# A change to a kernel

A Trainium2 kernel in raw Bass. Each change is traced through the code before it is run; then its result is given, and at the end why.

## The inputs

From the reference program:

~~~python
D_MODEL = 1024
BATCH = 1
SEQ = 512
DEPTH = 2
DEC_BATCH = 8
DEC_SEQ = 16
PAST_LEN = 256
CHUNK = 64
N_EVEN = (DEPTH + 1) // 2
N_ODD = DEPTH // 2
RMS_EPS = 1e-6
LN_EPS = 1e-5
CONF_DIM = 512
CONF_WIDTH = 31
SSD_HEADS = 8
SSD_HEAD_DIM = 64
SSD_DIM = SSD_HEADS * SSD_HEAD_DIM
SSD_STATE = 128
SSD_GROUPS = 2
SSD_CONV = 4
SSD_XBC = SSD_DIM + 2 * SSD_GROUPS * SSD_STATE
SSD_CHUNK = CHUNK
EV_PROJ = 2 * CONF_DIM + SSD_DIM + SSD_XBC + SSD_HEADS
EV_MIX = CONF_DIM + SSD_DIM
SC_DIM = 512
SC_WIDTH = 3
FOX_HEADS = 8
FOX_HEAD_DIM = 64
FOX_DIM = FOX_HEADS * FOX_HEAD_DIM
Q_BLOCK = 128
OD_PROJ = 3 * SC_DIM + 3 * FOX_DIM + FOX_HEADS
OD_MIX = SC_DIM + FOX_DIM
MEM_TOKENS = 256
MEM_HEADS = 4
MEM_HEAD_DIM = 128
MEM_DIM = MEM_HEADS * MEM_HEAD_DIM
FFN_DIM = -(-8 * D_MODEL // (3 * 256)) * 256
kernel_name = 'hybrid_stream_encoder_step'
~~~

The reference program's inputs, by name, type and shape:

~~~text
x_prompt: float32 [1, 512, 1024]
x_sample: float32 [8, 16, 1024]
state_conf_conv: float32 [1, 8, 30, 512]
state_ssd_conv: float32 [1, 8, 3, 1024]
state_ssd: float32 [1, 8, 8, 64, 128]
state_sconv: float32 [1, 8, 2, 512]
cache_fox_k: float32 [1, 8, 256, 8, 64]
cache_fox_v: float32 [1, 8, 256, 8, 64]
cache_fox_logf: float32 [1, 8, 256, 8]
cache_mem_k: float32 [2, 8, 256, 4, 128]
cache_mem_v: float32 [2, 8, 256, 4, 128]
mem_prompt: float32 [1, 256, 1024]
norm_mix_g: float32 [2, 1024]
norm_cross_g: float32 [2, 1024]
norm_mem_g: float32 [2, 1024]
norm_ffn_g: float32 [2, 1024]
ev_w_in: float32 [1, 1024, 2568]
ev_w_out: float32 [1, 1024, 1024]
conf_dw_w: float32 [1, 31, 512]
conf_dw_b: float32 [1, 512]
conf_ln_g: float32 [1, 512]
conf_ln_b: float32 [1, 512]
ssd_conv_w: float32 [1, 4, 1024]
ssd_conv_b: float32 [1, 1024]
ssd_dt_bias: float32 [1, 8]
ssd_a_log: float32 [1, 8]
ssd_d: float32 [1, 8]
ssd_norm_g: float32 [1, 512]
od_w_in: float32 [1, 1024, 3080]
od_w_out: float32 [1, 1024, 1024]
sconv_w: float32 [1, 3, 512]
fox_q_norm_g: float32 [1, 64]
fox_k_norm_g: float32 [1, 64]
fox_f_bias: float32 [1, 8]
xa_wq: float32 [2, 1024, 512]
xa_wk: float32 [2, 1024, 512]
xa_wv: float32 [2, 1024, 512]
xa_wo: float32 [2, 512, 1024]
xa_q_norm_g: float32 [2, 128]
xa_k_norm_g: float32 [2, 128]
ffn_w1: float32 [2, 1024, 2816]
ffn_w3: float32 [2, 1024, 2816]
ffn_w2: float32 [2, 2816, 1024]
~~~

## The kernel

This version passes the check below. Parts that the changes do not touch are left out, as marked.

~~~python
from contextlib import ExitStack
import numpy as np
import concourse.bass as bass
from concourse import mybir
F32 = mybir.dt.float32
F32R = mybir.dt.float32r
BF16 = mybir.dt.bfloat16
ALU = mybir.AluOpType
ACT = mybir.ActivationFunctionType
AX_X = mybir.AxisListType.X
P = 128
D = 1024
KD = D // P
SEQ, REQ, STEP = 512, 8, 16
NS = REQ * STEP
T = SEQ + NS
# ... lines 17 to 19 left out
PASSES = (4, 5, 5, 4, 4)
# ... lines 21 to 26 left out
HD = 64
MH, MT = 4, 256
# ... lines 29 to 40 left out
LAYERS = 2
# ... lines 42 to 65 left out
TILE0 = {k: v[0] for k, v in TILE.items() if k != "_"}
# ... lines 67 to 109 left out
USES = []
for _p, _n in enumerate(PASSES):
    USES += [("up", PASS0[_p] + _f, _s) for _f in range(_n) for _s in range(2)] + [("down", _p, _j) for _j in range(KD)]
USE = {_u: _i for _i, _u in enumerate(USES)}
# ... lines 114 to 130 left out
    _chunks("mv" + l, 2, WCH, lambda i: ("tile", TILE0["mv" + l] + 2))
# ... lines 132 to 152 left out
FQK = [0, 4, 1, 5, 2, 6, 3, 7]
FOX = [("prompt", j, qt) for j in range(NH // 2) for qt in reversed(range(4))]
for _p, _at in enumerate((5, 8, 12, 15)):
    FOX.insert(_at, ("run", _p, 0))
NFOX = len(FOX)
# ... lines 158 to 161 left out
KPAIR = PAST + STEP
def fox_width(it):
    return (FOX[it][2] + 1) * P if FOX[it][0] == "prompt" else KPAIR
NX = 10
# ... lines 166 to 169 left out
def build(nc, dram):
    ctx = ExitStack()
    with ctx:
        def sb(name, shape):
            return ctx.enter_context(nc.sbuf_tensor(name, shape, F32))
        def sem(name):
            return ctx.enter_context(nc.semaphore(name))
# ... lines 177 to 183 left out
        def pr(name, i=0, rows=P):
            o = PAR[name][0] + i
            return par[0:rows, o:o + 1]
        x = sb("resid", [P, KD, T])
        with nc.sbuf_tensor("ring_split", [P, RING, WCH], F32R) as ring_r:
# ... lines 189 to 192 left out
        with nc.sbuf_tensor("rstd_split", [P, 2, T], F32R) as rstd_r:
# ... lines 194 to 196 left out
        mkT = sb("mkT", [P, LAYERS, MH, MT])
        mem_rtok = sb("mem_rtok", [P, 2])
        mv = sb("mv", [P, LAYERS, 2, 512])
        small = sb("small", [P, 8])
# ... lines 201 to 203 left out
        stats = sb("stats", [P, 2, 8])
# ... lines 205 to 209 left out
        with nc.sbuf_tensor("front", [P, KD * T + ARENA], F32) as front:
# ... lines 211 to 216 left out
        WS_AT = GS_AT + 2 * GK * T
        END_AT = WS_AT + 4 * KD * P
# ... lines 219 to 223 left out
        def overlay(name, at, *shape):
            with ExitStack() as over:
                if at:
                    over.enter_context(nc.sbuf_tensor(name + "_room", [P, at], F32))
                return over.enter_context(nc.sbuf_tensor(name, [P, *shape], F32R))
        forget = overlay("forget", END_AT, SEQ)
        run_forget = overlay("run_forget", WS_AT, REQ // 2, KPAIR)
# ... lines 231 to 243 left out
        with nc.sbuf_tensor("front_r", [P, KD * T + ARENA], F32R) as front_r:
# ... lines 245 to 247 left out
        hs = ctx.enter_context(nc.sbuf_tensor("h_split", [P, 2, KD, T], F32R))
        ctx.enter_context(nc.sbuf_tensor("rows_room", [P, GS_AT - 2 * KD * T], F32R))
# ... lines 250 to 300 left out
        cacc = r(4, T)
        cgu = Region(r.at)(4, SC_ROW)
        r = Region(FQK_AT - KD * T)
        fqk = r(8, T)
# ... lines 305 to 319 left out
        finv = Region(END_AT + SEQ - KD * T)(REQ // 2, 2)
# ... lines 321 to 351 left out
        od_hi = [od_rows_r[:, (4 + k) * T:(5 + k) * T] for k in range(4)] + [fox_hi[:, j, :] for j in range(4)]
# ... lines 353 to 365 left out
            return src, ev_w[:, i % 2], lo
        def odout_piece(i):
            at = (CHUNK["odout"] + i // 2) % RING
            src, lo = (w[:, at, :].rearrange("p (k n) -> p k n", k=KD)[:, :, i % 2 * P:(i % 2 + 1) * P]
                       for w in (ring, ring_r))
            return src, od_w[:, i % 2], lo
        gate = [work[:, 2, :], work[:, 3, :]]
        p1, u2, u3, p5 = (work[:, i, b * (T // 2):(b + 1) * (T // 2)] for i in range(2) for b in range(2))
# ... lines 374 to 380 stand in the diff
        xPT = wf[:, 3 * 512:5 * 512].rearrange("p (b k m) -> p b k m", b=2, k=4)
        assert 5 * 512 <= 4 * T
        w7 = ws.rearrange("p s a c -> p (s a c)").rearrange("p (q a k n) -> p q a k n", q=4, a=2, k=4)
        wsum = [a.rearrange("p a b -> p (a b)")[:, 512 * i:512 * i + 512].rearrange("p (k n) -> p k n", k=4)
                for a in (mkT[:, 0], mv[:, 0]) for i in range(2)]
        G = [ctx.enter_context(nc.psum_tensor(f"G{i}", [P, 1024], F32)) for i in range(2)]
        S = ctx.enter_context(nc.psum_tensor("S", [P, 2, 512], F32))
        Q = ctx.enter_context(nc.psum_tensor("Q", [P, 2, 512], F32))
        QF = Q[:, :, :].rearrange("p a b -> p (a b)")
        HT = T // 2
        GF = [G[i][:, 512 - HT:512 + HT] for i in range(2)]
        fox_S = [S, G[0][:, :].rearrange("p (e m) -> p e m", e=2)]
        scan_X, scan_Y, scan_O, scan_S = G[0][:, 0:512], G[0][:, 512:1024], G[1][:, 0:512], G[1][:, 512:1024]
# ... lines 394 to 397 left out
        FT, FB = [], []
        for l in range(LAYERS):
            e = TILE0[f"wo{l}"] % 2
            FT.append([GF[e], SF, GF[1 - e], QFF])
            FB.append([[a[:, 0:HT], a[:, 512:512 + HT]] for a in
                       (G[e][:, :], S[:, :, :].rearrange("p a b -> p (a b)"), G[1 - e][:, :], QF)])
# ... lines 404 to 408 left out
        od_rows_hi, od_rows, od_high, od_split = map(sem, ("od_rows_hi", "od_rows", "od_high", "od_split"))
# ... lines 410 to 451 left out
        fox_done, fox_neg, fox_exp, fox_norm = map(sem, ("fox_done", "fox_neg", "fox_exp", "fox_norm"))
# ... lines 453 to 465 left out
        def tile_wait(eng, n):
            eng.wait_ge(tile_done, n + 1)
        def read_wait(eng, n):
            eng.wait_ge(read[n % 2], n // 2 + 1)
# ... lines 470 to 505 left out
        def operand_wait(eng, l, f, i):
            p = pass_of(f)
            at = PRODUCTS * (f - PASS0[p]) + i
            if f == 0:
                tile_wait(eng, TILE0[f"wo{l}"] + 1)
# ... lines 511 to 535 left out
        def _(sp):
# ... lines 537 to 539 left out
            def load(c, idx, free):
                array, _, width, _ = CHUNKS[c]
# ... lines 542 to 556 left out
            def short_conv_states():
                sp.wait_ge(sc_in, 16 * 4)
                for j in range(4):
                    read_wait(sp, TILE0["cgu"] + 2 * j + 1)
# ... lines 561 to 569 left out
        def _(pool):
            stores = [0]
            def store(dst, src, early=False):
                pool.dma_start(dst, src).then_inc(early_outs if early else outs, 16)
# ... lines 574 to 593 left out
            for j in range(4):
                read_wait(pool, TILE0["glu"] + 2 * j + 1)
# ... lines 596 to 599 left out
            for j in range(KD):
# ... lines 601 to 605 left out
                read_wait(pool, xbc_tile(j))
# ... lines 607 to 612 left out
            read_wait(pool, TILE0["mv1"])
            read_wait(pool, TILE0["mv1"] + 1)
# ... lines 615 to 625 left out
            def cross_caches(l, pairs, after, values_after=None):
                tile_wait(pool, after)
                for n in pairs:
                    pool.dma_start(xcache[l][n][0], dram["mem_k"][l, n]).then_inc(xcache_in[n], 16)
                if values_after is not None:
                    tile_wait(pool, values_after)
# ... lines 632 to 697 left out
            tile_wait(pool, TILE0["fqk"] + 7)
# ... lines 699 to 726 left out
        def _(pe):
# ... lines 728 to 737 left out
            def project(n, wslot, col, KT, rhs, cols=256, width=T, normed=None, halfway=None, scaled=None):
                out = begin(n)
                wide = min(512, width)
                for k in range(KT):
# ... lines 742 to 746 left out
                    first, last = k == 0, k == KT - 1
# ... lines 748 to 753 left out
            def split_product(n, slot, p, KT, rhs, weights="up", before=None, normed=None, start=0, stop=True):
                if not start:
                    begin(n, before)
                out = GF[n % 2]
                pe.wait_ge(split, p + 1)
                for k in range(KT):
                    if normed is not None:
                        pe.wait_ge(applied, normed + k)
                    for wpart, xpart in ((0, 0), (0, 1), (1, 0)):
                        w = split_weights(weights, slot, wpart)[:, k * P:(k + 1) * P]
                        for f in range(2):
                            fr = slice(f * HT, (f + 1) * HT)
                            m = mm(out[:, fr], w, (rhs[xpart][k] if start is None else rhs[:, xpart, start + k, :])[:, fr],
                                   k == 0 and not start and wpart + xpart == 0,
                                   stop and k == KT - 1 and wpart == 1)
                m.then_inc(tile_done if stop else half_used, 1)
# ... lines 770 to 836 left out
            def memory_keys(l):
                for n in range(4):
# ... lines 839 to 842 left out
                    if l == 0 and n == 1:
                        total = rstd[:, nstat[0] % 2, :]
                        last = sq[:, 1, :]
# ... lines 846 to 1022 left out
            for i in range(2, 8):
# ... lines 1024 to 1026 left out
                _, w_hi, w_lo = evout_piece(i)
# ... lines 1028 to 1037 left out
            def cross_and_ffn(l):
# ... lines 1039 to 1100 left out
                def run_turns(it):
                    out = begin(TILE0[f"xt{l}"] + it - 8)[:, 512:1024]
                    read_wait(pe, TILE0[f"xo{l}"] + it)
# ... lines 1104 to 1118 left out
                def output_half(n, f):
                    out = GF[(TILE0[f"wo{l}"] + n) % 2]
                    pe.wait_ge(wo_split, 4 * l + n // 2 + 1)
                    _, hi, lo = wo_chunk(l, n // 2)
# ... lines 1123 to 1131 left out
                read_wait(pe, TILE0[f"xt{l}"])
                read_wait(pe, TILE0[f"xt{l}"] + 1)
# ... lines 1134 to 1138 left out
                def tile_free(n):
# ... lines 1140 to 1142 left out
                    elif n < 3:
                        read_wait(pe, TILE0[f"wo{l}"] + 6 + n // 2)
# ... lines 1145 to 1148 left out
                    else:
                        kind, f, s = USES[n - 4]
# ... lines 1151 to 1172 left out
                def up_product(f, i):
# ... lines 1174 to 1186 left out
                    first = i in (0, 1, 3)
# ... lines 1188 to 1237 left out
            def frame_major_split(n, c):
                out = begin(n)
                pe.wait_ge(fv_split, 4)
                for k in range(KD):
# ... lines 1242 to 1244 left out
                    for s in range(2):
                        m = mm(out[:, s * 256:(s + 1) * 256], hs[:, 0, k, c * P:(c + 1) * P], fv_low(s)[:, k, :],
                               False, k == KD - 1, skip_group_check=True)
                m.then_inc(tile_done, 1)
            t0, p0 = TILE0["cgu"], PIECE0["cgu"]
            pe.wait_ge(down_read, DOWNS - KD + 5)
            split_product(t0, 0, p0, KD, hs, normed=APPLIED["mix1"] - KD + 1)
            pe.wait_ge(down_read, DOWNS)
            token_sums()
            split_product(t0 + 1, 1, p0 + 1, KD, hs)
            with pe.Fori(1, 4) as i:
                for j in range(2):
                    split_product(t0 + j, j, i * 2 + (p0 + j), KD, hs, before=i + (t0 + j) // 2)
# ... lines 1258 to 1261 left out
            narrow_sum(TILE0["f"], TILE0["fp"], f_parts)
            t0, p0 = TILE0["gb"], PIECE0["gb"]
            with pe.Fori(0, 2) as i:
                for j in range(2):
                    split_product(t0 + j, j, i * 2 + (p0 + j), KD, hs, before=i + (t0 + j) // 2)
            def fqk_stat(j):
                pe.wait_ge(q_eps, 4 + j + 1)
# ... lines 1269 to 1278 stand in the diff
                if it >= 2:
                    pe.wait_ge(fox_exp, it - 1)
                if kind == "prompt":
                    fr = slice(qt * P, (qt + 1) * P)
                    pe.wait_ge(applied, APPLIED[f"fqk.{2 * j + 1}"])
                    for a in range(0, w, 256):
                        z = min(a + 256, w)
                        for e in range(2):
                            half = slice(64 * e, 64 * e + 64)
                            mm(slot[:, e, a:z], fqk[half, j, fr], fqk[half, 4 + j, a:z], a == 0, False,
# ... lines 1289 to 1323 left out
            def fox_transposes(it):
                pe.wait_ge(fox_norm, it + 1)
# ... lines 1326 to 1337 left out
            def fox_values(it):
                kind, j, qt = FOX[it]
# ... lines 1340 to 1360 left out
            def fox_run_turns(it):
                out = value_tile(("turn", it))
                pe.wait_ge(value_read, VTILE["values", it] + 1)
                for i in range(2):
                    m = nc.tensor.transpose(out[:, i * P:(i + 1) * P], fov[:, FOX[it][1] % 2, i, :], ident)
                m.then_inc(value_done, 1)
            def odout_tile(i, ks):
                if ks[0] == 0:
                    begin(TILE0["odout"] + i)
                    pe.wait_ge(od_split, i + 1)
                out = odout_out(i)
                _, w_hi, w_lo = odout_piece(i)
                for k in ks:
                    for part, (w, rhs) in enumerate(((w_hi, od_hi), (w_hi, od_lo), (w_lo, od_hi))):
                        for f in range(2):
                            fr = slice(f * HT, (f + 1) * HT)
# ... lines 1377 to 1388 stand in the diff
                        pe.wait_ge(stat_read, nstat[0])
                    fox_transposes(it - 2)
                for kind, at in VSTEPS[it]:
                    if kind == "values":
                        fox_values(at)
                    else:
                        fox_run_turns(at)
                if NFOX <= it < NFOX + 2:
                    pe.wait_ge(od_rows, 4)
                    pe.wait_ge(fox_exp, it - 1)
                    odout_tile(NFOX + 1 - it, range(4))
# ... lines 1400 to 1404 left out
        def _(act):
            nsq, nsum, nstat, nself = [0], [0], [0], [0]
            def A(*a, **k):
                return nc.scalar.activation(*a, **k)
            def own(ins):
                ins.then_inc(act_self, 1)
                nself[0] += 1
                act.wait_ge(act_self, nself[0])
            def square(src, width=T):
# ... lines 1414 to 1416 left out
                A(sq[:, nsq[0] % 2, 0:width], src, ACT.Square).then_inc(sq_ready, 1)
                nsq[0] += 1
            def sums(tiles):
                nsum[0] += tiles
# ... lines 1421 to 1427 left out
            def inv_std(tiles, scale, eps=0, width=T):
                r = sums(tiles)[:, 0:width]
                A(r, QF[:, 0:width], ACT.Ln, scale=scale, bias=small[:, eps:eps + 1]).then_inc(stat_read, 1)
                act.wait_ge(stat_read, nstat[0])
                A(r, r, ACT.Exp, scale=-0.5).then_inc(rstd_ready, 1)
            def log_exp_table():
                nc.scalar.preload_act_table_set("natural_log_exp_and_others")
            def residual_inv_std(tiles):
                inv_std(tiles, 1.0 / D)
# ... lines 1437 to 1444 stand in the diff
                    read_wait(act, n0 + j)
                    square(dst(j), width)
                    if first and j == 0:
                        first()
                    if j:
                        inv_std(1, scale, eps, width)
                if last:
                    last()
                inv_std(1, scale, eps, width)
            def high_row(out, j, gain):
                A(out[0][j] if isinstance(out, list) else out[:, 0, j, :], x[:, j, :], ACT.Copy, scale=pr(gain, j)).then_inc(h_hi, 1)
            def high_part(name, u, s, done, count, i=0):
# ... lines 1457 to 1460 left out
                src, hi, _ = piece(name, u, s)
                A(hi, src, ACT.Copy).then_inc(high, 1)
            def residual_squares(name, each=None):
                for j in range(KD):
                    read_wait(act, TILE0[name] + j)
# ... lines 1466 to 1468 left out
            def operand_high(l, f, i):
# ... lines 1470 to 1474 left out
                src, hi, _ = up_operand(l, f, i)
                A(hi, src, ACT.Copy).then_inc(op_high, 1)
            def down_high(l, p, j):
# ... lines 1478 to 1480 left out
                src, hi, _ = piece(name, j, j % 2)
                A(hi, src, ACT.Copy).then_inc(high, 1)
# ... lines 1483 to 1487 left out
            def memory_scales():
# ... lines 1489 to 1492 left out
                A(r, QF[:, 0:MT], ACT.Ln, scale=1.0 / D, bias=small[:, 0:1]).then_inc(stat_read, 1)
                act.wait_ge(stat_read, nstat[0])
                own(A(mem_eps, r, ACT.Exp))
                A(r, r, ACT.Exp, scale=-0.5).then_inc(rstd_ready, 1)
            def memory_values(l, m2):
# ... lines 1498 to 1501 left out
                tile_wait(act, n)
                A(mv[:, 0, m2, :], G[n % 2][:, 0:512], ACT.Copy, scale=mem_rtok[:, m2:m2 + 1]).then_inc(read[n % 2], 1)
# ... lines 1504 to 1507 left out
            for j in range(4):
# ... lines 1509 to 1512 left out
                read_wait(act, n)
# ... lines 1514 to 1524 left out
            t0 = TILE0["glu"]
            for j in range(4):
                if j >= 2:
                    read_wait(act, t0 + 2 * (j - 2) + 1)
# ... lines 1529 to 1533 left out
            def xbc_rows(j):
                n = xbc_tile(j)
                tile_wait(act, n)
                a, b = padded(xbcp, j, XW - 1, XPROMPT, XREQ, XW - 1)
                A(a, G[n % 2][:, 0:SEQ], ACT.Copy)
                A(b, runs(G[n % 2][:, SEQ:T]), ACT.Copy).then_inc(read[n % 2], 1)
# ... lines 1540 to 1547 left out
            A(dtb[:, 2, :], dtb[:, 2, :], ACT.Ln, bias=small[0:NH, 2:3]).then_inc(dt_log, 1)
# ... lines 1549 to 1554 left out
            A(r, QF[:, 0:T], ACT.Copy).then_inc(stat_read, 1)
            act.wait_ge(stat_read, nstat[0])
            A(r, r, ACT.Copy, scale=1.0 / CONF).then_inc(rstd_ready, 1)
# ... lines 1558 to 1568 left out
            A(dtb[:, 2, :], dtb[:, 2, :], ACT.Exp, scale=-1.0).then_inc(de_ready, 1)
# ... lines 1570 to 1575 left out
            tile_wait(act, n)
# ... lines 1577 to 1583 left out
            for k in range(4):
                act.wait_ge(applied, APPLIED["var"] - 3 + k)
                A(h[:, k, :], acc[:, k, :], ACT.Silu, scale=pr("lng", k), bias=pr("lnb", k)).then_inc(mixed, 1)
# ... lines 1587 to 1595 left out
            for c in range(NCH):
# ... lines 1597 to 1607 left out
                if c < RUN:
                    if c >= 2:
                        act.wait_ge(scan_s, c - 1)
                    A(btok[c % 2], scan_B, ACT.Copy).then_inc(btok_ready, 1)
# ... lines 1612 to 1615 left out
                if c == 1:
                    act.wait_ge(scan_s, 1)
                    A(hT, scan_S, ACT.Copy).then_inc(state_ready, 1)
                    act.wait_ge(scan_run, 1)
                    A(yrun, scan_O, ACT.Copy).then_inc(run_off, 1)
# ... lines 1621 to 1623 left out
            def evout_high_rows(ks):
                for k in ks:
                    A(ev_hi[:, k, :], h[:, k, :], ACT.Copy).then_inc(ev_rows_hi, 1)
            def evout_high(i):
                c = CHUNK["evout"] + i // 2
                if i >= 4:
                    tile_wait(act, TILE0["evout"] + i - 2)
                act.wait_ge(chunk_in[c % RING], 16 * (c // RING + 1))
                src, hi, _ = evout_piece(i)
                A(hi, src, ACT.Copy).then_inc(ev_high, 1)
# ... lines 1634 to 1640 left out
            def cross_and_ffn(l):
                act.wait_ge(outs, 16 * (ODD_OUTS if l else SCAN_OUTS))
                first = NX * l
# ... lines 1644 to 1652 left out
                def turned(it):
                    b, i = it % 2, first + it
                    act.wait_ge(Q_done, i + 1)
                    if it >= 2:
                        tile_wait(act, TILE0[f"xo{l}"] + it - 2)
                    A(xPT[:, b, :, :].rearrange("p a b -> p (a b)"), Q[:, b, :], ACT.Copy)\
                        .then_inc(Q_read[b], 1)
                def output_high(i):
                    c = CHUNK[f"wo{l}"] + i
                    act.wait_ge(chunk_in[c % RING], 16 * (c // RING + 1))
                    src, hi, _ = wo_chunk(l, i)
                    A(hi, src, ACT.Copy).then_inc(wo_high, 1)
# ... lines 1665 to 1670 left out
                t0 = TILE0[f"q{l}"]
                head_norms(lambda j: xq[l][:, j, :], t0, 4, 1.0 / P, eps=5, out=GF,
                           after=beside_head,
                           last=lambda: exps(0))
# ... lines 1675 to 1688 left out
                def gate_high(f):
                    act.wait_ge(g_raw, l * KH + f + 1)
                    A(gs[:, 0, f - PASS0[pass_of(f)], :], gate[f % 2], ACT.Copy).then_inc(g_high, 1)
# ... lines 1692 to 1704 left out
                def row_high_part(row):
# ... lines 1706 to 1713 left out
                    A(rows7[:, row, 0], src, ACT.Copy).then_inc(row_high, 1)
# ... lines 1715 to 1717 left out
                def up_steps(f):
                    p = pass_of(f)
                    q, n, last = strassen(l, f), USE["up", f, 0], f == PASS0[p] + PASSES[p] - 1
# ... lines 1721 to 1725 left out
                    A(p1, y, ACT.Copy).then_inc(copied, 1)
# ... lines 1727 to 1730 left out
                    A(p5, z, ACT.Copy).then_inc(copied, 1)
# ... lines 1732 to 1735 left out
                    A(u2, y, ACT.Copy).then_inc(copied, 1)
# ... lines 1737 to 1741 left out
                    A(u3, y, ACT.Copy).then_inc(copied, 1)
# ... lines 1743 to 1754 left out
                for p, n in enumerate(PASSES):
# ... lines 1756 to 1760 left out
                    last = p == len(PASSES) - 1
# ... lines 1762 to 1788 left out
            def token_scales():
# ... lines 1790 to 1794 left out
                A(r, QF[:, 0:T], ACT.Ln, scale=1.0 / D, bias=small[:, 0:1]).then_inc(stat_read, 1)
# ... lines 1796 to 1798 left out
                A(r, r, ACT.Exp, scale=-0.5).then_inc(rstd_ready, 1)
            def high_part1(q):
                if q < len(PIECES1):
                    high_part(*PIECES1[q], tile_done, odd_tile(q - 2) + 1)
            def fv_high(i):
                c = CHUNK["fv"] + i // 2
                act.wait_ge(chunk_in[c % RING], 16 * (c // RING + 1))
                src, hi, _ = fv_piece(i)
                A(hi, src, ACT.Copy).then_inc(fv_high_done, 1)
            t0 = TILE0["cgu"]
            for j in range(4):
                if j >= 2:
                    read_wait(act, t0 + 2 * (j - 2) + 1)
                evacuate(tmp[:, j % 2, :], t0 + 2 * j, out=GF)
                high_part1(2 * j + 2)
                if j == 0:
                    token_scales()
                high_part1(2 * j + 3)
# ... lines 1817 to 1819 left out
            for c in range(NCH):
                if c == NCH - 1:
                    evacuate(f_parts, TILE0["fp"])
                n = fv_tile(c)
                tile_wait(act, n)
                A(fv[:, c, :], G[n % 2][:, 0:512], ACT.Copy, scale=rtok[:, c:c + 1]).then_inc(read[n % 2], 1)
            act.wait_ge(f_abs, 1)
            own(A(fx, fx, ACT.Exp, scale=-1.0))
            A(fx, fx, ACT.Ln, bias=small[0:NH, 2:3]).then_inc(f_log, 1)
            for q in range(8, 12):
# ... lines 1830 to 1842 stand in the diff
                if it >= 2:
                    act.wait_ge(turn_done, it - 1)
                for e in range(2):
# ... lines 1846 to 1851 stand in the diff
                if it >= 2:
                    act.wait_ge(value_done, VTILE["values", it - 2] + 1)
                if FOX[it][0] == "run":
                    A(fPT[0:STEP, b, :, PAST:PAST + P], Q[0:STEP, :, PAST:PAST + P], ACT.Copy)
                    w = PAST
                A(fPT[:, b, :, 0:w], Q[:, :, 0:w], ACT.Copy).then_inc(turn_read, 1)
            def odout_high(i):
                if i < 2:
                    tile_wait(act, TILE0["fqk"] + 7)
                    c = CHUNK["odout"]
                else:
                    c = CHUNK["odout"] + i // 2
                    tile_wait(act, TILE0["odout"] + i - 2)
# ... lines 1865 to 1871 stand in the diff
                    fox_turned(it - 2)
                if it in (9, 11):
                    odout_high((it - 9) // 2)
            act.wait_ge(outs, 16 * ODD_OUTS)
            for j in range(KD):
                if j < 6:
                    odout_high(j + 2)
                read_wait(act, TILE0["odout"] + j)
# ... lines 1880 to 1883 left out
        def _(dve):
            v = nc.vector
            nself, nnorm, nadd = [0], [0], [0]
            def own(ins):
                ins.then_inc(dve_self, 1)
                nself[0] += 1
                dve.wait_ge(dve_self, nself[0])
            def norm(pairs, gain, width=T):
                m = nnorm[0]
                dve.wait_ge(rstd_ready, m + 1)
                for j, (dst, src) in enumerate(pairs):
                    v.scalar_tensor_tensor(out=dst, in0=src, scalar=gain(j), in1=rstd[:, m % 2, 0:width],
                                           op0=ALU.mult, op1=ALU.mult).then_inc(applied, 1)
                nnorm[0] += 1
            def norm_x(name):
                norm([(h[:, k, :], x[:, k, :]) for k in range(KD)], lambda k: pr(name, k))
            def add_residual(name, after=None, total=None, out=G, special={}):
                for j in range(KD):
                    n = TILE0[name] + j
                    tile_wait(dve, n)
# ... lines 1904 to 1910 left out
            def add_square(name, j, width=T, total=None):
# ... lines 1912 to 1916 left out
                if j == 2:
# ... lines 1918 to 1920 left out
                    v.tensor_tensor(total, sq[:, 0, 0:width], sq[:, 1, 0:width], ALU.add).then_inc(added, 1)
                else:
                    dve.wait_ge(added, nadd[0])
                    v.tensor_tensor(total, total, sq[:, (j - 1) % 2, 0:width], ALU.add).then_inc(added, 1)
# ... lines 1925 to 1938 left out
            v.memset(small[:, 2:3], 1.0).then_inc(small_ready, 1)
# ... lines 1940 to 1944 left out
            for k in range(KD):
                v.tensor_scalar(memh[:, 0, k, :], memx[:, k, :], pr("mem0", k), None, ALU.mult).then_inc(mem_scaled, 1)
# ... lines 1947 to 1972 left out
            def step_sizes():
                n = TILE0["dt"]
                tile_wait(dve, n)
                v.tensor_scalar(dtb[:, 1, :], G[n % 2][0:NH, 0:T], pr("dtb", 0, NH), None, ALU.add)\
                    .then_inc(read[n % 2], 1)
                read_wait(dve, n)
# ... lines 1979 to 1988 left out
            def conv_taps(count):
                for at in range(taps_done[0], taps_done[0] + count):
# ... lines 1991 to 1996 left out
                    else:
                        dve.wait_ge(conv, at - 1)
                        ins = v.scalar_tensor_tensor(out=out, in0=src, scalar=tap, in1=out,
# ... lines 2000 to 2004 left out
            for j in range(4):
                n = TILE0["glu"] + 2 * j
                read_wait(dve, n)
                tile_wait(dve, n + 1)
# ... lines 2009 to 2012 left out
                read_wait(dve, n + 1)
# ... lines 2014 to 2016 left out
            def conv_sum(first, ready, part):
# ... lines 2018 to 2020 left out
                for k in range(1, 4):
                    ready(k)
                    if k > 1:
                        dve.wait_ge(conv_added, first + k - 1)
# ... lines 2025 to 2027 left out
            def decay_sums():
# ... lines 2029 to 2051 left out
                for at, w, s0, ns in ((0, P, 0, 4), (SEQ, STEP, 4, REQ)):
                    seg = lambda row: dtb[:, row, at:at + w * ns].rearrange("p (s t) -> p s t", s=ns)
                    ins = v.tensor_tensor(seg(2), seg(3), csend[:, s0:s0 + ns].unsqueeze(2).broadcast_to([NH, ns, w]),
# ... lines 2055 to 2057 left out
            for j in range(KD):
# ... lines 2059 to 2063 left out
                read_wait(dve, xbc_tile(j))
# ... lines 2065 to 2067 left out
                for w in range(XW):
                    for i in range(2):
# ... lines 2070 to 2072 left out
                        else:
                            dve.wait_ge(xconv, done - 1)
                            ins = v.scalar_tensor_tensor(out=out[i], in0=src, scalar=pr("xw", j * XW + w),
# ... lines 2076 to 2083 left out
            read_wait(dve, TILE0["tok"])
# ... lines 2085 to 2089 left out
            def scan_inputs(c):
# ... lines 2091 to 2098 left out
                for gr in range(2):
                    dve.wait_ge(lm_ready, 2 * c + gr + 1)
                    ins = v.tensor_tensor(Pm[b][:, 4 * gr:4 * gr + 4, :], Lm[:, 4 * gr:4 * gr + 4, :],
# ... lines 2102 to 2147 left out
            v.tensor_tensor(h0T.rearrange("p r (h d) -> p (r h) d", d=HD),
                            h0T.rearrange("p r (h d) -> p (r h) d", d=HD),
                            decay[:, 4:NSEG, :].rearrange("p r h -> p (r h)").unsqueeze(2)
                            .broadcast_to([P, REQ * NH, HD]), ALU.mult).then_inc(run_decayed, 1)
            for gr in range(2):
                norm([(h[:, 4 + 2 * gr + k, :],) * 2 for k in range(2)], lambda k: pr("gn", 2 * gr + k))
            def cross_and_ffn(l):
                dve.wait_ge(outs, 16 * (ODD_OUTS if l else SCAN_OUTS))
                own(v.memset(xqb[l], 0.0))
                first = NX * l
# ... lines 2158 to 2181 left out
                def results(it):
# ... lines 2183 to 2185 left out
                    if it < 8:
# ... lines 2187 to 2190 left out
                        ins = v.tensor_tensor(lo, o, hi.bitcast(F32), ALU.subtract)
                    else:
                        b = it % 2
                        dve.wait_ge(prob_ready, first + it + 1)
                        ins = v.tensor_tensor(xov[l][:, b, :, :], o[:, 0:512].rearrange("p (s d) -> p s d", s=2),
                                              stats[:, b, 6:8].unsqueeze(2).broadcast_to([P, 2, MT]), ALU.mult)
                    ins.then_inc(read[n % 2], 1)
                def run_results(it):
                    n = TILE0[f"xt{l}"] + it - 8
                    tile_wait(dve, n)
                    for part in range(2):
                        for sl in range(2):
                            at = SEQ + (2 * (it - 8) + sl) * 2 * STEP
                            for odd in range(2):
# ... lines 2205 to 2211 left out
                                else:
                                    ins = v.tensor_tensor(lo, src, hi.bitcast(F32), ALU.subtract)
# ... lines 2214 to 2292 left out
                def plain_steps(f):
                    u = l * PLAIN + f
                    g, tiles = gate[f % 2], [FT[l][USE["up", f, s] % 4] for s in range(2)]
# ... lines 2296 to 2299 left out
                    v.tensor_tensor(g, tiles[0], std, ALU.mult).then_inc(a_read, 1)
# ... lines 2301 to 2308 left out
                    v.tensor_tensor(g, g, tiles[1], ALU.mult).then_inc(b_read, 1)
# ... lines 2310 to 2316 left out
                def up_steps(f):
                    p = pass_of(f)
                    q, n, last = strassen(l, f), USE["up", f, 0], f == PASS0[p] + PASSES[p] - 1
# ... lines 2320 to 2353 left out
                for p, n in enumerate(PASSES):
# ... lines 2355 to 2359 left out
                    last = p == len(PASSES) - 1
# ... lines 2361 to 2391 left out
            def evout_rows(j):
                if j == 0:
                    dve.wait_ge(ev_used, 2)
                    evout_low_rows(range(4, 6))
                    tile_wait(dve, TILE0["evout"] + 1)
# ... lines 2397 to 2412 left out
            def forget_sums():
                n = TILE0["f"]
                tile_wait(dve, n)
                v.tensor_tensor(fl, G[n % 2][0:NH, 0:T], odd_std[0:NH], ALU.mult).then_inc(read[n % 2], 1)
                read_wait(dve, n)
# ... lines 2418 to 2429 left out
                for at in (32, 96):
                    ins = v.tensor_tensor(forget[at:at + NH, :], fcp, forget[0:NH, :].bitcast(F32), ALU.subtract)
                ins.then_inc(forget_ready, 1)
            taps = [0]
            def short_conv(j):
                dve.wait_ge(sc_in, 16 * 4)
                read_wait(dve, TILE0["cgu"] + 2 * j + 1)
                for w in range(SW):
                    for i in range(2):
# ... lines 2439 to 2442 left out
                        else:
                            dve.wait_ge(gbc, taps[0] - 1)
                            ins = v.scalar_tensor_tensor(out=out, in0=src, scalar=pr("sw", j * SW + w), in1=out,
# ... lines 2446 to 2448 left out
            for j in range(4):
                n = TILE0["cgu"] + 2 * j
                read_wait(dve, n)
# ... lines 2452 to 2455 left out
                tile_wait(dve, n + 1)
# ... lines 2457 to 2467 left out
            for j in range(4):
                ins = v.tensor_tensor(cacc[:, j, :], cacc[:, j, :], odd_std, ALU.mult)
            own(ins)
            forget_sums()
            for j in range(4):
                n = TILE0["gb"] + j
                tile_wait(dve, n)
                v.tensor_tensor(cacc[:, j, :], cacc[:, j, :], GF[n % 2], ALU.mult).then_inc(read[n % 2], 1)
            def fox_maxima(it):
                b, w = it % 2, fox_width(it)
                dve.wait_ge(fox_done, it + 1)
                v.tensor_reduce(stats[:, b, 0:2], fox_S[b][:, :, 0:w], AX_X, ALU.max, negate=True)\
                    .then_inc(fox_neg, 1)
            def request_sums():
                dve.wait_ge(flog_in, 16 * 2)
                for e in range(2):
                    ins = v.tensor_copy(flog[64 * e:64 * e + NH, :, PAST:KPAIR],
                                        fl[:, SEQ + 64 * e:SEQ + 64 * e + 64].rearrange("p (r t) -> p r t", r=4))
                own(ins)
                for rq in range(4):
                    ins = v.tensor_tensor_scan(out=flog[0:64 + NH, rq, :],
                                               data0=cst("ones", 64 + NH)[:, 0:1].broadcast_to([64 + NH, KPAIR]),
                                               data1=flog[0:64 + NH, rq, :], initial=0.0, op0=ALU.mult, op1=ALU.add)
                own(ins)
            def request_low(e):
                lo = slice(64 * e + 32, 64 * e + 32 + NH)
                own(v.tensor_tensor(run_forget[lo, :, :], flog[64 * e:64 * e + NH, :, :],
                                    run_forget[64 * e:64 * e + NH, :, :].bitcast(F32), ALU.subtract))
            def request_queries():
                rows = slice(0, FLOG_ROWS)
                v.tensor_tensor(run_query[rows, :, :].rearrange("p r (h t) -> p r h t", h=NH),
                                run_forget[rows, :, PAST:KPAIR].bitcast(F32).unsqueeze(2)
                                .broadcast_to([FLOG_ROWS, REQ // 2, NH, STEP]),
                                cst("d8")[rows, :].unsqueeze(1).unsqueeze(3)
                                .broadcast_to([FLOG_ROWS, REQ // 2, NH, STEP]), ALU.mult)
            def query_blocks():
                dve.wait_ge(run_zero, 2)
                for e in range(2):
                    half = slice(64 * e, 64 * e + 64)
                    ins = v.tensor_copy(qblk[half, :, :, STEP * e:STEP * (e + 1)].rearrange("p r j t -> p j r t"),
                                        fqk[half, 0:4, SEQ:T].rearrange("p j (r t) -> p j r t", r=REQ))
                ins.then_inc(run_ready, 1)
            def conv_row_low(k):
                dve.wait_ge(od_rows_hi, k + 1)
                v.tensor_tensor(od_lo[k], cacc[:, k, :], od_hi[k].bitcast(F32), ALU.subtract).then_inc(od_rows, 1)
            def key_eps(j):
                at = SQUARE0["fqk"] + j
# ... lines 2515 to 2534 stand in the diff
                dve.wait_ge(fox_exp, it + 1)
                if kind == "run":
                    v.reciprocal(finv[:, p, :], stats[:, b, 4:6]).then_inc(fox_norm, 1)
                    return
                own(v.reciprocal(stats[:, b, 6:8], stats[:, b, 4:6]))
# ... lines 2540 to 2545 stand in the diff
                out = fox_V[m % 2]
                dve.wait_ge(value_done, m + 1)
                if kind == "prompt":
                    fr = slice(qt * P, (qt + 1) * P)
                    own(v.tensor_copy(fox_hi[:, j, fr], out[:, 0:P]))
                    ins = v.tensor_tensor(fox_lo[j // 2][:, j % 2, fr], out[:, 0:P], fox_hi[:, j, fr].bitcast(F32),
                                          ALU.subtract)
                else:
                    dve.wait_ge(fox_norm, it + 1)
                    ins = v.tensor_tensor(fov[:, j % 2, :, :], out[:, 0:2 * P].rearrange("p (i d) -> p i d", i=2),
                                          finv[:, j, :].unsqueeze(2).broadcast_to([P, 2, P]), ALU.mult)
                ins.then_inc(value_read, 1)
            def fox_run_results(it):
                m, at = VTILE["turn", it], SEQ + 2 * FOX[it][1] * STEP
# ... lines 2560 to 2568 left out
                own(ins)
                for e in range(2):
                    half = slice(64 * e, 64 * e + 64)
                    for a in range(2):
                        ins = v.tensor_tensor(new_rows(fox_lo[a][half]), srcs[e][:, 2 * a:2 * a + 2],
                                              new_rows(fox_hi[half])[:, 2 * a:2 * a + 2].bitcast(F32), ALU.subtract)
                ins.then_inc(value_read, 1)
            def odout_low(i):
                dve.wait_ge(od_high, i + 1)
                src, hi, lo = odout_piece(i)
                v.tensor_tensor(lo, src, hi.bitcast(F32), ALU.subtract).then_inc(od_split, 1)
            dve.wait_ge(applied, APPLIED["fqk.7"])
            for it in range(NFOX + 4):
                if it == 8:
# ... lines 2583 to 2589 stand in the diff
                if it == 2:
                    request_queries()
                if it == 3:
                    query_blocks()
                for kind, at in VSTEPS[it]:
                    if kind == "values":
                        fox_results(at)
                    else:
# ... lines 2598 to 2605 left out
            add_residual("odout", odout_rows, tmp[:, 0, :], GF, {1: SF})
# ... lines 2607 to 2611 left out
def _weights(w, width=256):
# ... lines 2613 to 2644 left out
def kernel(**inputs):
# ... lines 2646 to 2670 left out
    put("fk", np.tile(a["fox_k_norm_g"][0], 2)[:, None])
# ... lines 2672 to 2733 left out
    fk = r["o_fk"].transpose(2, 1, 0).reshape(T, NH, HD)
# ... lines 2735 to 2749 left out
~~~

## The check

Each version is built for the chip and then run in the instruction-level simulator with its race detector on. The run must end, and the outputs must be finite and agree with the reference within bounds. A version can fail by a data race, a semaphore race, a deadlock, NaN or inf, wrong values, a read of memory that it has not written, or a refusal by the build. The simulator fills memory that was never written with NaN and refuses most reads of bytes that still belong to an earlier tile.

## Change 1, to the kernel above

~~~diff
--- before.py
+++ after.py
@@ -374,7 +374,7 @@
         wf = work[:, :, :].rearrange("p a b -> p (a b)")
         flog = wf[:, 2 * T:2 * T + REQ // 2 * KPAIR].rearrange("p (r t) -> p r t", r=REQ // 2)
         FLOG_ROWS = 64 + 32 + NH
-        fP = [a.rearrange("p a b -> p (a b)").rearrange("p (e m) -> p e m", e=2) for a in (mkT[:, 0], mv[:, 0])]
+        fP = [a.rearrange("p a b -> p (a b)").rearrange("p (e m) -> p e m", e=2) for a in (mv[:, 0], mkT[:, 0])]
         fPT = wf[:, 0:4 * 512].rearrange("p (b e m) -> p b e m", b=2, e=2)
         fov = wf[:, 4 * 512:5 * 512].rearrange("p (b e m) -> p b e m", b=2, e=2)
         xP = wf[:, 0:3 * 512].rearrange("p (b s m) -> p b s m", b=3, s=2)
@@ -1269,10 +1269,6 @@
                 stat(0, 1, cst("half"), src=sq[:, nready[0] % 2, :])
                 nready[0] += 1
             t0, p0 = TILE0["fqk"], PIECE0["fqk"]
-            for j in range(8):
-                split_product(t0 + j, j % 2, p0 + j, KD, hs)
-                if j:
-                    fqk_stat(j - 1)
             def fox_scores(it):
                 kind, j, qt = FOX[it]
                 slot, w = fox_S[it % 2], fox_width(it)
@@ -1377,12 +1373,18 @@
                             m = mm(out[:, fr], w[:, k, :], rhs[k][:, fr], k + part == 0, k == KD - 1 and part == 2)
                 if ks[-1] == KD - 1:
                     m.then_inc(tile_done, 1)
-            fox_scores(0)
-            fqk_stat(7)
+            for j in range(8):
+                if j == 7:
+                    fox_scores(0)
+                split_product(t0 + j, j % 2, p0 + j, KD, hs)
+                if j:
+                    fqk_stat(j - 1)
             read_wait(pe, TILE0["fqk"] + 6)
             read_wait(pe, TILE0["fqk"] + 7)
-            for it in range(NFOX + 4):
-                if 1 <= it < NFOX:
+            fox_scores(1)
+            fqk_stat(7)
+            for it in range(2, NFOX + 4):
+                if it < NFOX:
                     fox_scores(it)
                 if 2 <= it <= NFOX + 1:
                     if it == 2:
@@ -1437,8 +1439,10 @@
             def evacuate(dst, n, func=ACT.Copy, width=T, out=G):
                 tile_wait(act, n)
                 A(dst, out[n % 2][:, 0:width], func).then_inc(read[n % 2], 1)
-            def head_norms(dst, n0, tiles, scale, width=T, out=G, after=None, first=None, eps=0, last=None):
+            def head_norms(dst, n0, tiles, scale, width=T, out=G, after=None, first=None, eps=0, last=None, ahead=None):
                 for j in range(tiles):
+                    if ahead:
+                        ahead(j)
                     evacuate(dst(j), n0 + j, width=width, out=out)
                     if after:
                         after(j)
@@ -1830,13 +1834,6 @@
                 high_part1(q + 2)
             act.wait_ge(sc_out, 16 * 8)
             act.wait_ge(f_ready, 1)
-            def fqk_splits(j):
-                high_part1(14 + j)
-                if 1 <= j <= 4:
-                    read_wait(act, TILE0["gb"] + j - 1)
-                    A(od_hi[j - 1], cacc[:, j - 1, :], ACT.Copy).then_inc(od_rows_hi, 1)
-            head_norms(lambda j: fqk[:, FQK[j], :], TILE0["fqk"], 8, 1.0 / HD, out=GF,
-                       after=fqk_splits, eps=5)
             def fox_exps(it):
                 b, w = it % 2, fox_width(it)
                 act.wait_ge(fox_neg, it + 1)
@@ -1846,6 +1843,13 @@
                     m = A(fP[b][:, e, 0:w], fox_S[b][:, e, 0:w], ACT.Exp, bias=stats[:, b, e:e + 1],
                           accum_out=stats[:, b, 4 + e:5 + e])
                 m.then_inc(fox_exp, 1)
+            def fqk_splits(j):
+                high_part1(14 + j)
+                if 1 <= j <= 4:
+                    read_wait(act, TILE0["gb"] + j - 1)
+                    A(od_hi[j - 1], cacc[:, j - 1, :], ACT.Copy).then_inc(od_rows_hi, 1)
+            head_norms(lambda j: fqk[:, FQK[j], :], TILE0["fqk"], 8, 1.0 / HD, out=GF,
+                       after=fqk_splits, eps=5, ahead=lambda j: fox_exps(0) if j == 7 else None)
             def fox_turned(it):
                 b, w = it % 2, fox_width(it)
                 act.wait_ge(turn_done, it + 1)
@@ -1865,7 +1869,7 @@
                 act.wait_ge(chunk_in[c % RING], 16 * (c // RING + 1))
                 src, hi, _ = odout_piece(i)
                 A(hi, src, ACT.Copy).then_inc(od_high, 1)
-            for it in range(NFOX + 2):
+            for it in range(1, NFOX + 2):
                 if it < NFOX:
                     fox_exps(it)
                 if it >= 2:
@@ -2515,20 +2519,6 @@
                 dve.wait_ge(sq_ready, at + 1)
                 v.scalar_tensor_tensor(out=sq[:, at % 2, :], in0=eps_row, scalar=1e-6, in1=sq[:, at % 2, :],
                                        op0=ALU.mult, op1=ALU.add).then_inc(q_eps, 1)
-            key_eps(0)
-            for j in range(8):
-                if 2 <= j < 6:
-                    conv_row_low(j - 2)
-                if j == 1:
-                    request_sums()
-                if j == 6:
-                    tile_wait(dve, TILE0["fqk"] + 7)
-                    own(v.tensor_copy(run_forget[0:FLOG_ROWS, :, :], flog[0:FLOG_ROWS, :, :]))
-                if j < 7:
-                    key_eps(j + 1)
-                if j == 7:
-                    fox_maxima(0)
-                norm([(fqk[:, FQK[j], :],) * 2], lambda _: small[:, 4:5] if FQK[j] < 4 else pr("fk"))
             def fox_normalise(it):
                 b, w = it % 2, fox_width(it)
                 kind, p, _ = FOX[it]
@@ -2540,6 +2530,20 @@
                 for e in range(2):
                     ins = v.tensor_scalar(fP[b][:, e, 0:w], fP[b][:, e, 0:w], stats[:, b, 6 + e:7 + e], None, ALU.mult)
                 ins.then_inc(fox_norm, 1)
+            key_eps(0)
+            for j in range(8):
+                if 2 <= j < 6:
+                    conv_row_low(j - 2)
+                if j == 1:
+                    request_sums()
+                if j == 6:
+                    fox_maxima(0)
+                    fox_normalise(0)
+                    tile_wait(dve, TILE0["fqk"] + 7)
+                    own(v.tensor_copy(run_forget[0:FLOG_ROWS, :, :], flog[0:FLOG_ROWS, :, :]))
+                if j < 7:
+                    key_eps(j + 1)
+                norm([(fqk[:, FQK[j], :],) * 2], lambda _: small[:, 4:5] if FQK[j] < 4 else pr("fk"))
             def fox_results(it):
                 kind, j, qt = FOX[it]
                 m = VTILE["values", it]
@@ -2583,7 +2587,7 @@
                     dve.wait_ge(outs, 16 * ODD_OUTS)
                 if 1 <= it < NFOX:
                     fox_maxima(it)
-                if 1 <= it <= NFOX:
+                if 2 <= it <= NFOX:
                     fox_normalise(it - 1)
                 if it in (0, 1):
                     request_low(it)
~~~

### Trace

1. The diff, in order.
 - `fP`: item parity 0 takes `mv[:, 0]`, parity 1 takes `mkT[:, 0]`; SBUF only.
 - PE: the fqk product loop moves below the `def`s. `fox_scores(0)` (PSUM `S`) is issued before product 7, and `fox_scores(1)` (PSUM `G[0]`) after the two `read_wait`s and before `fqk_stat(7)` (`Q`). The item loop starts at 2.
 - `head_norms` gains `ahead`, called before each evacuation.
 - ACT: `fox_exps` moves above `head_norms`; `ahead` runs `fox_exps(0)` at j = 7. The later ACT loop starts at 1.
 - DVE: `fox_maxima(0)` moves from j = 7 to j = 6, joined by `fox_normalise(0)`, before the wait on fqk tile 7. The loop's normalise starts at `it` = 2.

2. Shapes of `fP`. `mkT[:, 0]` has MH·MT = 4·256 = 1024 columns; `mv[:, 0]` has 2·512 = 1024. Both split into (2, 512), and the widest item is 512. Every printed use goes through `fP[b]`, so writer and scaler swap together. Layer 0 of both arrays also backs `wsum`, so both were already working space in the layer-0 feed-forward part.

3. Is `fP[0]` now written while its new home still holds something live? The printed users of `mv[:, 0]` are `memory_values` near the start and `wsum`, used in the feed-forward block. The odd layer's fqk products come after `pe.wait_ge(down_read, DOWNS)`, so the feed-forward products are past, and the first exponential sits behind `fox_neg` 1, hence behind PE work later still. The definition of `eps_row`, which `key_eps(7)` reads after `fox_exps(0)`, is left out. If it lay in `mkT[:, 0]`, the swap keeps item 0 off it, and `fP[1]` is first written after `fox_neg` 2, which DVE issues after its whole fqk loop. No printed line puts it in `mv[:, 0]`.

4. Data for `fox_scores(0)`. `FOX[0]` is ("prompt", 0, 3): w = 512, and the operands are `fqk[half, 0, 384:512]` and `fqk[half, 4, ...]`. `FQK` begins 0, 4, so norms 0 and 1 write those rows. The line `pe.wait_ge(applied, APPLIED[f"fqk.{2 * j + 1}"])` asks for fqk.1. Issuing it before norm 7 therefore reads finished rows. `FOX[1]` is ("prompt", 0, 2): the same pair, width 384, the same wait. The forget rows come from `forget_sums`, which DVE runs before its fqk loop; the PE wait for them falls in omitted lines of the same function.

5. Does the new order close a cycle at product 7? PE now runs product 6, `fqk_stat(5)`, scores 0, product 7, `fqk_stat(6)`, read waits, scores 1, `fqk_stat(7)`.
 - `fqk_stat(5)` waits `q_eps` 4+5+1 = 10, which is `key_eps(5)`, issued in DVE trip j = 4.
 - Scores 0 needs only norm 1, and DVE reaches that at j = 1.
 - DVE j = 5: `key_eps(6)` needs square 6, which ACT issues in trip 6; norm 5 needs `inv_std` 5, also ACT trip 6, fed by stat 5. Neither needs product 7.
 - DVE j = 6: `fox_maxima(0)` waits `fox_done` 1, available after scores 0.
 - ACT trip 7: `fox_exps(0)` waits `fox_neg` 1. `fox_normalise(0)` waits `fox_exp` 1. No leg depends on tile 7.
 - Then DVE waits for tile 7. PE product 7 needs the slot of tile 5, evacuated in ACT trip 5, and `split` for piece 7.

 The chain advances in one direction only.

6. Can the weight split for product 7 depend on the delayed ACT work? The calls `high_part1(2j+2)`, `2j+3` cover up to 9, `q + 2` covers 10 to 13, and `14 + j` covers the rest. With 8 + 4 + 8 = 20 pieces, fqk piece 7 is index 19, so its high part is issued at j = 5, waiting on the tile of index 17, fqk tile 5. This precedes `fox_exps(0)`. The low half's code is left out; the DVE lines of this loop contain no such split, so moving maxima there does not hold one back.

7. The tail. DVE `key_eps(7)` waits square 7; ACT reaches it after `fox_exps(0)` and evacuating tile 7. `inv_std` 6 needs stat 6, issued right after product 7, whose `q_eps` 11 came from `key_eps(6)`. Norm 6 then proceeds. PE `read_wait`s on tiles 6 and 7 are met by ACT evacuations; scores 1 adds no wait beyond norm 1; `fqk_stat(7)` waits `q_eps` 12 from `key_eps(7)`, issued before norm 6. `inv_std` 7 and norm 7 follow. Nothing stalls for good.

8. PSUM. Scores 0 fills `S`; product 7 uses `GF[n % 2]`, columns 192 to 832 of a `G` tensor; stats use `Q`. Could DVE or ACT reading `S` meet a PE write in one bank? The Trainium skill's PSUM page makes any two engines on one bank and quadrant a collision. `S` is its own tensor, and scores 2, the next writer, stays behind `pe.wait_ge(fox_exp, it - 1)` = 1, itself after the maxima. Scores 1 takes `G[0]`, where tile 6 or 7 lived; both `read_wait`s stand before it. The swap of scores 1 with `fqk_stat(7)` touches `G[0]` against `Q`, so separate banks.

9. Is `Q` free when transposes begin? At `it == 2` PE waits `stat_read` for `nstat[0]`, a build-time count that already includes `fqk_stat(7)`. `fox_transposes(0)` then waits `fox_norm` 1. The dropped PE trips 0 and 1 also dropped `VSTEPS[0]` and `VSTEPS[1]`; values need a transpose, first issued in trip 2, so these can hold no work.

10. Same-engine order on DVE. The skill's Vector page says the pipeline flush does not make a read after a write safe. `fox_normalise(0)` waits `fox_exp` for the sums, wraps its reciprocal in `own`, and only then uses `stats[:, 0, 6:8]` as scalars. The following `run_forget` copy shares no bytes with `fP[0]` and reads `flog`, closed by `own` in `request_sums`. Neighbouring norms touch `fqk` and `rstd`. The scaled `fP[0]` is handed to PE by `fox_norm`.

11. Counts. `fox_neg`, `fox_exp` and `fox_norm` each rise once per item, still in item order: 0 in the fqk loop, 1 onward later. ACT's loop from 1 and normalise from `it` = 2 (item 1) neither repeat nor skip an item; `fox_turned(0)` still comes at `it` = 2. On ACT, `sq` and `rstd` turns are unaffected, since `fox_exps` uses neither. Names are bound before use: `fox_exps` precedes `head_norms`, `fox_normalise` precedes its call, and `fox_scores` its own.

12. Weighing. No cycle, bank clash or early read appears. The riskiest new access is the early write of `fP[0]` into `mv[:, 0]` by `fox_exps(0)`, closed by `act.wait_ge(fox_neg, it + 1)` behind PE work issued after the feed-forward; some hidden alias of these buffers remains the only doubt. The forecast is a pass.

Verdict before the run: it passes the check (chance of passing: 82 in 100).

### Result

The version passed the check. It also gave the right result on a Trainium2 chip.

## Why change 1 passed

A near version deadlocked:

~~~text
DeadlockException: Deadlock detected!
simulate(): machine quiescent with 17 timeline(s) still parked — deadlock:
  core 0 I-14091: parked on SemWait { wait: SyncWait { sync_type: semaphore, id: 218, ant_name: Some("fox_neg"), wait_mode: sem_ge_imm, wait_value: Some(1), wait_reg: None }, receive_overhead_ns: 8 }
  core 0 I-17461: parked on SemWait { wait: SyncWait { sync_type: semaphore, id: 168, ant_name: Some("sq_ready"), wait_mode: sem_ge_imm, wait_value: Some(64), wait_reg: None }, receive_overhead_ns: 7 }
[cut]
~~~

From that version to this one:

~~~diff
--- before.py
+++ after.py
@@ -1440,6 +1440,8 @@
                 tile_wait(act, n)
                 A(dst, out[n % 2][:, 0:width], func).then_inc(read[n % 2], 1)
-            def head_norms(dst, n0, tiles, scale, width=T, out=G, after=None, first=None, eps=0, last=None):
+            def head_norms(dst, n0, tiles, scale, width=T, out=G, after=None, first=None, eps=0, last=None, ahead=None):
                 for j in range(tiles):
+                    if ahead:
+                        ahead(j)
                     evacuate(dst(j), n0 + j, width=width, out=out)
                     if after:
@@ -1843,6 +1845,4 @@
                 m.then_inc(fox_exp, 1)
             def fqk_splits(j):
-                if j == 7:
-                    fox_exps(0)
                 high_part1(14 + j)
                 if 1 <= j <= 4:
@@ -1850,5 +1850,5 @@
                     A(od_hi[j - 1], cacc[:, j - 1, :], ACT.Copy).then_inc(od_rows_hi, 1)
             head_norms(lambda j: fqk[:, FQK[j], :], TILE0["fqk"], 8, 1.0 / HD, out=GF,
-                       after=fqk_splits, eps=5)
+                       after=fqk_splits, eps=5, ahead=lambda j: fox_exps(0) if j == 7 else None)
             def fox_turned(it):
                 b, w = it % 2, fox_width(it)
@@ -2538,12 +2538,10 @@
                     request_sums()
                 if j == 6:
+                    fox_maxima(0)
+                    fox_normalise(0)
                     tile_wait(dve, TILE0["fqk"] + 7)
                     own(v.tensor_copy(run_forget[0:FLOG_ROWS, :, :], flog[0:FLOG_ROWS, :, :]))
                 if j < 7:
                     key_eps(j + 1)
-                if j == 6:
-                    fox_maxima(0)
-                if j == 7:
-                    fox_normalise(0)
                 norm([(fqk[:, FQK[j], :],) * 2], lambda _: small[:, 4:5] if FQK[j] < 4 else pr("fk"))
             def fox_results(it):
~~~

The most fragile spot is the handshake among key square 7, `fox_exps(0)` and `fox_maxima(0)`. ACT issues `fox_exps(0)` before square 7, and it waits `act.wait_ge(fox_neg, it + 1)`, that is 1. DVE must therefore produce that count before it waits for square 7. Here it does: at j = 6 `fox_maxima(0)` stands ahead of `key_eps(j + 1)`, which is `key_eps(7)` with `dve.wait_ge(sq_ready, at + 1)`.

The near version had `fox_maxima(0)` after `key_eps(7)`, while `fqk_splits(7)` called `fox_exps(0)` after evacuating tile 7 but before its square. ACT waited for `fox_neg` 1 and DVE for square 7. The message shows both ends: I-14091 on `fox_neg` 1 and I-17461 on `sq_ready` 64. That 64 is square 7 is likely, because `SQUARE0` is not printed.

The rule comes from the code: each engine meets its own waits in order. Moving the call to `ahead` alone would leave the cycle, since `fox_exps(0)` would still precede square 7 (not run). The DVE order breaks it. The new `fox_normalise(0)` wait is also safe: `fox_exp` 1 needs ACT trip 6 and scores 0, and PE issues scores 0 before product 7.

The trace in hindsight. The forecast was right. Steps 5 and 7 decided it: maxima 0 needs only scores 0, and `key_eps(7)` comes after it on DVE, so square 7 may follow `fox_exps(0)`. The recounts hold: `q_eps` 10, 11 and 12, piece index 14 + 5 = 19, `GF` columns 192 to 832. Step 7 did not state that reversing maxima 0 and `key_eps(7)` would close a cycle; the near run shows it. Step 3 rested on the unprinted `eps_row`, step 4 on left-out forget waits, step 6 on the unprinted low split, step 9 on the left-out `VSTEPS` and the count in `nstat`. The pass settles these for this version as run; it does not tell where `eps_row` lies.

To carry over. When a later stage's first item is pulled into the last trips of an earlier loop on several engines, check on each engine that the signal it gives comes before any wait fed by work queued behind the receiver's wait for that signal.
